# A change to a kernel

A Trainium2 kernel in Tile. Each change is traced through the code before it is run; then its result is given, and at the end why.

## The inputs

From the reference program:

~~~python
D_MODEL = 1024
BATCH = 1
SEQ = 1024
DEPTH = 1
CHUNK = 64
Q_BLOCK = 128
HEAD_DIM = 64
N_RET_HEADS = 8
N_FOX_HEADS = 8
RET_WIDTH = N_RET_HEADS * HEAD_DIM
FOX_WIDTH = N_FOX_HEADS * HEAD_DIM
MIX_WIDTH = RET_WIDTH + FOX_WIDTH
N_MEM = 256
N_XATTN_HEADS = 4
XATTN_HEAD_DIM = D_MODEL // N_XATTN_HEADS
D_FF = -(-8 * D_MODEL // (3 * 256)) * 256
ROPE_BASE = 10000.0
EPS = 1e-6
NEG_INF = -1e30
IN_SIZES = (RET_WIDTH, RET_WIDTH, RET_WIDTH, RET_WIDTH, FOX_WIDTH, FOX_WIDTH, FOX_WIDTH, N_FOX_HEADS)
IN_WIDTH = sum(IN_SIZES)
kernel_name = "hymba_retention_fox_hybrid_block"
_drawn_inputs = setup_inputs
def setup_inputs(seed: int = 0) -> dict:
    key = jax.random.key(seed)
    ks = jax.random.split(key, 24)
    f32 = jnp.float32
    D = D_MODEL
    def w(k, shape, fan_in):
        return jax.random.normal(k, shape, f32) * fan_in ** -0.5
    def gain(k, shape):
        return 1.0 + 0.02 * jax.random.normal(k, shape, f32)
    return {
        "x": jax.random.normal(ks[0], (BATCH, SEQ, D), f32),
        "mem": jax.random.normal(ks[1], (BATCH, N_MEM, D), f32),
        "g_mix": gain(ks[2], (DEPTH, D)),
        "w_in": w(ks[3], (DEPTH, D, IN_WIDTH), D),
        "b_forget": jax.random.uniform(ks[4], (DEPTH, N_FOX_HEADS), f32, 1.0, 4.0),
        "g_ret_out": gain(ks[5], (DEPTH, N_RET_HEADS, HEAD_DIM)),
        "g_fox_q": gain(ks[6], (DEPTH, HEAD_DIM)),
        "g_fox_k": gain(ks[7], (DEPTH, HEAD_DIM)),
        "w_out": w(ks[8], (DEPTH, MIX_WIDTH, D), MIX_WIDTH),
        "g_xattn": gain(ks[9], (DEPTH, D)),
        "w_xq": w(ks[10], (DEPTH, D, D), D),
        "w_xkv": w(ks[11], (DEPTH, D, 2 * D), D),
        "g_mem": gain(ks[12], (DEPTH, D)),
        "g_xq": gain(ks[13], (DEPTH, XATTN_HEAD_DIM)),
        "g_xk": gain(ks[14], (DEPTH, XATTN_HEAD_DIM)),
        "w_xo": w(ks[15], (DEPTH, D, D), D),
        "g_ffn": gain(ks[16], (DEPTH, D)),
        "w_gate": w(ks[17], (DEPTH, D, D_FF), D),
        "w_up": w(ks[18], (DEPTH, D, D_FF), D),
        "w_down": w(ks[19], (DEPTH, D_FF, D), D_FF),
    }
def setup_inputs(seed=0):
    import zlib
    import numpy as np
    out = dict(_drawn_inputs(seed))
    spreads = {}
    factors = {'g_mix': 2.878,
     'g_ret_out': 6.616,
     'g_fox_q': 8.0,
     'g_fox_k': 8.0,
     'g_xattn': 8.0,
     'g_mem': 8.0,
     'g_xq': 8.0,
     'g_xk': 8.0,
     'g_ffn': 11.866}
    for name, (base, spread) in spreads.items():
        noise = np.random.default_rng([zlib.crc32(name.encode()), seed]).standard_normal(out[name].shape)
        drawn = base * np.exp(spread * noise) if base else spread * noise
        out[name] = __import__('jax').numpy.asarray(drawn.astype(out[name].dtype))
    for name, factor in factors.items():
        out[name] = (out[name] * factor).astype(out[name].dtype)
    return out
~~~

## The kernel

This version passes the check below.

~~~python
import math
from contextlib import ExitStack
import numpy as np
import concourse.bacc as bacc
import concourse.bass as bass
import concourse.tile as tile
from concourse import mybir
from concourse.bass_utils import run_bass_kernel_spmd
F32 = mybir.dt.float32
F32R = mybir.dt.float32r
AF = mybir.ActivationFunctionType
ALU = mybir.AluOpType
AX = mybir.AxisListType
PSUM = bass.MemoryType.PSUM
DRAM = bass.MemoryType.DRAM
P = 128
D = 1024
T = 1024
NT = T // P
KC = D // P
HD = 64
NP_ = 4
RW = 512
M = 256
NX = 4
XD = 256
FF = 2816
NF_ = FF // P
ROPE_BASE = 10000.0
CHUNK = 64
EPS = 1e-6
BIG = 3.0e38
def shape_constants():
    i = np.arange(P)
    gam = 1.0 - 2.0 ** (-5.0 - np.arange(8, dtype=np.float64))
    same = (i[:, None] // CHUNK) == (i[None, :] // CHUNK)
    dist = i[None, :] - i[:, None]
    w = np.where(same, gam[:, None, None] ** np.abs(dist), np.where(dist > 0, gam[:, None, None] ** np.maximum(dist, 0), 0.0))
    w = w * gam[:, None, None] ** -(i[None, None, :] + 1.0)
    dmask = w.transpose(1, 0, 2)
    g = (gam[:, None] ** (i[None, :] + 1.0)) * HD ** -0.5
    gq = np.repeat(g.reshape(NP_, 2, 1, P), HD, axis=2).reshape(NP_, P, P).transpose(1, 0, 2)
    kdec = (gam[:, None] ** (P - 1.0 - i[None, :])).T
    cdec = np.repeat((gam ** P).reshape(NP_, 2, 1), HD, axis=2).reshape(NP_, P).T
    inv = np.float32(ROPE_BASE) ** (-np.arange(0, HD, 2, dtype=np.float32) / np.float32(HD))
    ang = (np.arange(T, dtype=np.float32)[:, None] * inv[None, :].astype(np.float32)).astype(np.float32)
    cs = np.stack([np.cos(ang.astype(np.float64)), np.sin(ang.astype(np.float64))], 1)
    cs = cs.reshape(NT, P, 2, HD // 2).transpose(1, 0, 2, 3)
    c = lambda a: np.ascontiguousarray(a.astype(np.float32))
    return {
        "c_ident": c(np.eye(P)),
        "c_dmask": c(dmask),
        "c_gq": c(gq),
        "c_kdec": c(kdec),
        "c_cdec": c(cdec),
        "c_cs": c(cs),
        "c_tri": c(i[:, None] <= i[None, :]),
    }
SLOW = 2.0
SLOW2 = 1.8
SLOW3 = 1.6
class Driver:
    def __init__(self):
        self.now = 0.0
        self.slow = SLOW
        self.threads = []
        self.slots = {}
    def spawn(self, gen, delay=0.0):
        self.threads.append([self.now + delay, None, gen])
    def _step(self, th):
        try:
            v = next(th[2])
        except StopIteration:
            return False
        if callable(v):
            th[1] = v
        else:
            cost, delay = v
            self.now += cost
            th[0], th[1] = self.now + delay * self.slow, None
        return True
    def _ready(self, th):
        return th[0] <= self.now and (th[1] is None or th[1]())
    def run(self, main):
        line = [self.now, None, main]
        while line is not None or self.threads:
            th = next((t for t in self.threads if self._ready(t)), None)
            if th is not None:
                if not self._step(th):
                    self.threads.remove(th)
            elif line is not None and self._ready(line):
                if not self._step(line):
                    line = None
            else:
                self.now += 100.0
                if self.now > 5e6:
                    def where(g):
                        r = []
                        while g is not None:
                            r.append((g.__name__, g.gi_frame.f_lineno if g.gi_frame else None)); g = g.gi_yieldfrom
                        return r
                    for t in self.threads + ([line] if line else []): print(where(t[2]), t[0])
                    raise AssertionError("the chains wait for each other")
    def take(self, tag, n, hold):
        sl = self.slots.setdefault(tag, [0.0] * n)
        yield lambda: min(sl) <= self.now
        sl[sl.index(min(sl))] = self.now + hold
def trace(tc, a, out):
    nc = tc.nc
    ctx = ExitStack()
    drv = Driver()
    def pool(name, bufs=1, side="left", space=None, stack=None):
        kw = dict(name=name, bufs=bufs)
        if space is not None:
            kw["space"] = space
        else:
            kw["side"] = side
        if space != DRAM:
            kw["reuse_waits"] = "tile"
        cm = tc.tile_pool(**kw)
        return (stack or ctx).enter_context(cm)
    mm, act, dve, pol, sp = nc.tensor, nc.scalar, nc.vector, nc.gpsimd, nc.sync
    f32 = lambda t: t.bitcast(F32)
    TR = 109.0
    HOP = 120.0
    act.preload_act_table_set("natural_log_exp_and_others")
    NG = NT // 2
    dram = pool("scratch", space=DRAM)
    o_dram = [dram.tile([KC, P, 2 * P], F32, name=f"o_dram{g}") for g in range(NG)]
    o2_dram = [dram.tile([KC, P, 2 * P], F32, name=f"o2_dram{g}") for g in range(NG)]
    f_dram = dram.tile([8, T], F32, name="f_dram")
    base = pool("base")
    raws = pool("raws", 3)
    ident = base.tile([P, P], F32, name="ident")
    sp.dma_start(ident, a["c_ident"])
    sm = pool("small", 2)
    ps = pool("ps", 1, space=PSUM)
    ps_mm = lambda: ps.tile([P, 512], F32, name="ps_mm", tag="mm", bufs=2)
    ps_s = lambda: ps.tile([P, 512], F32, name="ps_s", tag="s", bufs=3)
    ps_tp = lambda: ps.tile([P, 4, P], F32, name="ps_tp", tag="tp", bufs=2)
    ps_pv = lambda: ps.tile([P, 512], F32, name="ps_pv", tag="pv", bufs=1)
    take_s = lambda hold: drv.take("s", 3, hold)
    take_tp = lambda hold: drv.take("tp", 2, hold)
    wA = pool("wA", 5)
    wB = [None]
    wcount = [0]
    def split_w(raw, shape, wide=False):
        wp = wA
        if wB[0] is not None:
            wp = wA if wcount[0] % 8 < 5 else wB[0]
            wcount[0] += 1
        hi = wp.tile(shape, F32R, name="w_hi", tag="whi")
        lo = wp.tile(shape, F32R, name="w_lo", tag="wlo")
        act.copy(hi, raw)
        dve.tensor_tensor(lo, raw, f32(hi), ALU.subtract)
        return hi, lo
    def load_rows(src, k2, width, segs):
        raw = raws.tile([P, 2, 520 if width > 512 else 512], F32, name="raw", tag="raw")
        v = src[k2 * 2 * P:(k2 + 1) * 2 * P, :].rearrange("(k p) c -> p k c", p=P)
        off = 0
        for c0, m, pitch, n in segs:
            if m == 1:
                sp.dma_start(raw[:, :, off:off + n], v[:, :, c0:c0 + n])
            else:
                s0 = c0 % pitch
                for k in range(2):
                    pieces = v[:, k, c0 - s0:c0 - s0 + m * pitch].rearrange("p (s c) -> p s c", s=m)[:, :, s0:s0 + n]
                    sp.dma_start(raw[:, k, off:off + m * n].rearrange("p (s c) -> p s c", s=m), pieces)
            off += m * n
        return split_w(raw[:, :, :width], [P, 2, width])
    def load_cols(src, c):
        return [load_rows(src[:, c * 512:(c + 1) * 512], k2, 512, [(0, 1, 0, 512)]) for k2 in range(KC // 2)]
    def load_full(src):
        return [load_cols(src, c) for c in range(2)]
    def prod3(o, xh, xl, wh, wl, first, last):
        mm.matmul(o, xh, wh, start=first, stop=False)
        mm.matmul(o, xh, wl, start=False, stop=False)
        mm.matmul(o, xl, wh, start=False, stop=last)
    def gemm(o, x, w, c0, c1):
        xh, xl = x
        for k in range(KC):
            wh, wl = w[k // 2]
            prod3(o, xh[:, k, :], xl[:, k, :], wh[:, k % 2, c0:c1], wl[:, k % 2, c0:c1], k == 0, k == KC - 1)
            yield 3 * (max(c1 - c0, 256) / 2.4 + 2.5), 0.0
    def rstd(ss, n, inv):
        ms = sm.tile([P, 8], F32, name="ms", tag="n_ms", bufs=3)[:, :n]
        y = sm.tile([P, 8], F32, name="y", tag="n_y", bufs=3)[:, :n]
        t = sm.tile([P, 8], F32, name="t", tag="n_t", bufs=3)[:, :n]
        r = sm.tile([P, 8], F32, name="r", tag="n_r", bufs=3)[:, :n]
        dve.tensor_scalar(ms, ss, inv, EPS, ALU.mult, ALU.add)
        act.activation(t, ms, AF.Ln)
        act.activation(y, t, AF.Exp, scale=-0.5)
        dve.tensor_tensor(t, ms, y, ALU.mult)
        dve.scalar_tensor_tensor(t, t, -0.5, y, ALU.mult, ALU.mult)
        dve.scalar_tensor_tensor(r, t, 1.5, y, ALU.add, ALU.mult)
        return r
    def transpose_split(src, n, hi, lo):
        for b in range(0, n, 4):
            yield from take_tp(1800)
            tp = ps_tp()
            for j in range(4):
                mm.transpose(tp[:, j, :], src[:, (b + j) * P:(b + j + 1) * P], ident)
            act.copy(hi[:, b:b + 4, :], tp)
            dve.tensor_tensor(lo[:, b:b + 4, :], tp, f32(hi[:, b:b + 4, :]), ALU.subtract)
            yield 4 * TR, 0.0
    def norm(xt, gbc, xs):
        ss = sm.tile([P, 1], F32, name="ss", tag="ss1")
        act.activation(xs, xt, AF.Square, accum_out=ss)
        r = rstd(ss, 1, 1.0 / D)
        dve.scalar_tensor_tensor(xs, xt, r, gbc, ALU.mult, ALU.mult)
    def bcast(dst, src):
        sp.dma_start(dst, src.unsqueeze(0).to_broadcast([P, D]))
    order = []
    for p in range(NP_):
        order += [("r", p), ("f", p)]
    weights = {}
    def load_chunk(c):
        if c >= len(order):
            return
        kind, p = order[c]
        first, n = (0, 4) if kind == "r" else (4, 3)
        segs = [(first * RW + p * P, n, RW, P)]
        if c == 0:
            segs.append((7 * RW, 1, 0, 8))
        width = n * P + (8 if c == 0 else 0)
        weights[c] = [load_rows(a["w_in"], k2, width, segs) for k2 in range(KC // 2)]
    A = ExitStack()
    hnp = pool("hnT", NT, stack=A)
    X = ExitStack()
    xp = pool("xp", 3, side="right", stack=X)
    gmix = xp.tile([P, D], F32, name="gmix", tag="gmix", bufs=1)
    hnT = []
    def run_now(gen):
        for v in gen:
            if not callable(v):
                drv.now += v[0]
    for t in range(NT):
        xt = xp.tile([P, D], F32, name="xt", tag="xt")
        sp.dma_start(xt, a["x"][t * P:(t + 1) * P, :])
        if t == 0:
            bcast(gmix, a["g_mix"])
        if t == 1:
            load_chunk(0)
        hi = hnp.tile([P, KC, P], F32R, name="hn_hi", tag="hi")
        lo = hnp.tile([P, KC, P], F32R, name="hn_lo", tag="lo")
        xs = xp.tile([P, D], F32, name="xs", tag="xs")
        norm(xt, gmix, xs)
        for b in range(0, KC, 4):
            tp = ps_tp()
            for j in range(4):
                mm.transpose(tp[:, j, :], xs[:, (b + j) * P:(b + j + 1) * P], ident)
            act.copy(hi[:, b:b + 4, :], tp)
            dve.tensor_tensor(lo[:, b:b + 4, :], tp, f32(hi[:, b:b + 4, :]), ALU.subtract)
        hnT.append((hi, lo))
    X.close()
    FX = ExitStack()
    foxp = pool("fox", 1, side="right", stack=FX)
    RT = ExitStack()
    retp = pool("ret", 1, side="right", stack=RT)
    dmask = retp.tile([P, 8, P], F32, name="dmask")
    gqt = retp.tile([P, NP_, P], F32, name="gqt")
    kdec = retp.tile([P, 8], F32, name="kdec")
    cdec = retp.tile([P, NP_], F32, name="cdec")
    cs = retp.tile([P, NT, 2, HD // 2], F32, name="cs")
    gret = retp.tile([P, NP_], F32, name="gret")
    state = [retp.tile([P, P], F32, name=f"state{i}") for i in range(2)]
    tri = retp.tile([P, P], F32, name="tri")
    gqk = base.tile([P, 2], F32, name="gqk")
    bf = retp.tile([P, 8], F32, name="bf")
    ff = retp.tile([P, NT, 8], F32, name="ff")
    sp.dma_start(cs, a["c_cs"])
    sp.dma_start(gqt, a["c_gq"])
    sp.dma_start(dmask, a["c_dmask"])
    sp.dma_start(kdec, a["c_kdec"])
    sp.dma_start(cdec, a["c_cdec"])
    sp.dma_start(gret, a["g_ret_out"].rearrange("(c h) d -> (h d) c", h=2))
    sp.dma_start(tri, a["c_tri"])
    for half in range(2):
        sp.dma_start(gqk[half * HD:(half + 1) * HD, 0:1], a["g_fox_q"].unsqueeze(1))
        sp.dma_start(gqk[half * HD:(half + 1) * HD, 1:2], a["g_fox_k"].unsqueeze(1))
    dve.tensor_scalar(gqk[:, 0:1], gqk[:, 0:1], -(HD ** -0.5), None, ALU.mult)
    sp.dma_start(bf, a["b_forget"].unsqueeze(0).to_broadcast([P, 8]))
    for s in state:
        dve.memset(s, 0.0)
    o_done = [0] * NG
    RG = 2
    def ret_gate(p, g, ro, rg):
        n, nh = RG, 2 * RG
        r3 = lambda x: x.rearrange("p t (h d) -> p (t h) d", d=HD)
        fl = lambda x: x.rearrange("p t c -> p (t c)")
        mu = sm.tile([P, nh], F32, name="mu", tag="mu")
        vs = sm.tile([P, nh], F32, name="vs", tag="vs")
        dve.tensor_reduce(mu, r3(ro), AX.X, ALU.add)
        dve.tensor_scalar(mu, mu, 1.0 / HD, None, ALU.mult)
        pol.tensor_tensor(r3(ro), r3(ro), mu.unsqueeze(2).to_broadcast([P, nh, HD]), ALU.subtract)
        sq = retp.tile([P, n, P], F32, name="sq", tag="sq", bufs=1)
        act.activation(fl(sq), fl(ro), AF.Square)
        dve.tensor_reduce(vs, r3(sq), AX.X, ALU.add)
        r = rstd(vs, nh, 1.0 / HD)
        act.activation(fl(sq), fl(rg), AF.Exp, scale=-1.0)
        act.activation(fl(sq), fl(sq), AF.Ln, bias=1.0)
        act.activation(fl(sq), fl(sq), AF.Exp, scale=-1.0)
        pol.tensor_tensor(fl(rg), fl(rg), fl(sq), ALU.mult)
        pol.tensor_tensor(r3(ro), r3(ro), r.unsqueeze(2).to_broadcast([P, nh, HD]), ALU.mult)
        pol.tensor_tensor(fl(ro), fl(ro), fl(rg), ALU.mult)
        yield 0.0, 9000.0
        yield from take_tp(1500)
        tp = ps_tp()
        for j in range(n):
            mm.transpose(tp[:, j, :], ro[:, j, :], ident)
        ot = retp.tile([P, n, P], F32, name="ret_ot", tag="sq", bufs=1)
        act.activation(ot, tp[:, :n, :], AF.Identity, scale=gret[:, p:p + 1])
        sp.dma_start(o_dram[g][p].rearrange("p (n t) -> p n t", n=n), ot)
        o_done[g] += 1
        yield n * TR, 0.0
    def ret_tile(p, t, v, rot, ro, prev):
        yield lambda: prev[0] == t
        yield from take_tp(1200)
        tp = ps_tp()
        mm.transpose(tp[:, 0, :], rot[:, 0:P], ident)
        mm.transpose(tp[:, 1, :], rot[:, P:2 * P], ident)
        qT = retp.tile([P, P], F32, name="qT", tag="qT", bufs=2)
        kT = retp.tile([P, P], F32, name="kT", tag="kT", bufs=2)
        act.copy(kT, tp[:, 1, :])
        dve.tensor_tensor(qT, tp[:, 0, :], gqt[:, p, :], ALU.mult)
        if t < NT - 1:
            k2 = retp.tile([P, 2, HD], F32, name="k2", tag="k2", bufs=2)
            pol.tensor_tensor(k2, rot[:, P:2 * P].rearrange("p (h d) -> p h d", h=2),
                              kdec[:, 2 * p:2 * p + 2].unsqueeze(2).to_broadcast([P, 2, HD]), ALU.mult)
        yield 2 * TR, 1400.0
        sm_ = retp.tile([P, 2, P], F32, name="sm_", tag="sm_", bufs=2)
        for h in range(2):
            yield from take_s(1100)
            r = slice(h * HD, (h + 1) * HD)
            sT = ps_s()
            mm.matmul(sT[:, :P], kT[r, :], qT[r, :], start=True, stop=True)
            dve.tensor_tensor(sm_[:, h, :], sT[:, :P], dmask[:, 2 * p + h, :], ALU.mult)
            yield 218.0, 0.0
        s = state[p % 2]
        if t < NT - 1:
            yield from take_s(1100)
            kv = ps_s()
            mm.matmul(kv[:, 0:P], k2.rearrange("p h d -> p (h d)"), v, start=True, stop=True)
        yield 218.0, 1300.0
        yield from take_s(1100)
        pv = ps_s()
        if t:
            mm.matmul(pv[:, 0:P], qT, s, start=True, stop=False, skip_group_check=True)
        for h in range(2):
            c = slice(h * HD, (h + 1) * HD)
            mm.matmul(pv[:, c], sm_[:, h, :], v[:, c], start=t == 0, stop=True, skip_group_check=True)
        act.copy(ro[:, t % RG, :], pv[:, 0:P])
        if t < NT - 1:
            for h in range(2):
                r = slice(h * HD, (h + 1) * HD)
                if t:
                    dve.scalar_tensor_tensor(s[r, r], s[r, r], cdec[r, p:p + 1], kv[r, r], ALU.mult, ALU.add)
                else:
                    dve.tensor_copy(s[r, r], kv[r, r])
        prev[0] = t + 1
        yield 650.0, 0.0
    def ret_main(c, p):
        w = weights.pop(c)
        prev = [0]
        for t in range(NT):
            if t % RG == 0:
                ro = retp.tile([P, RG, P], F32, name="ro", tag="ro", bufs=2)
                rg = retp.tile([P, RG, P], F32, name="rg", tag="rg", bufs=2)
            o1 = ps_mm()
            if c == 0:
                o2 = ps_mm()
                yield from gemm(o1[:, :260], hnT[t], w, 0, 260)
                yield from gemm(o2[:, :260], hnT[t], w, 260, 520)
                qk, v_, g_, f_ = o1[:, 0:256], [o1[:, 256:260], o2[:, 0:124]], o2[:, 124:252], o2[:, 252:260]
            else:
                yield from gemm(o1, hnT[t], w, 0, 512)
                qk, v_, g_, f_ = o1[:, 0:256], [o1[:, 256:384]], o1[:, 384:512], None
            v = retp.tile([P, P], F32, name="v", tag="v", bufs=2)
            off = 0
            for piece in v_:
                n = piece.shape[1]
                act.copy(v[:, off:off + n], piece)
                off += n
            act.copy(rg[:, t % RG, :], g_)
            if f_ is not None:
                act.copy(ff[:, t, :], f_)
            ra = retp.tile([P, 4, 2, 32], F32, name="ra", tag="ra", bufs=1)
            rb = retp.tile([P, 4, 2, 32], F32, name="rb", tag="rb")
            bc = lambda i: cs[:, t, i, :].unsqueeze(1).to_broadcast([P, 8, 32])
            m3 = lambda x: x.rearrange("p g s d -> p (g s) d")
            dve.tensor_tensor(m3(ra), qk.rearrange("p (a d) -> p a d", d=32), bc(0), ALU.mult)
            dve.tensor_tensor(m3(rb), qk.rearrange("p (a d) -> p a d", d=32), bc(1), ALU.mult)
            pol.tensor_tensor(ra[:, :, 0, :], ra[:, :, 0, :], rb[:, :, 1, :], ALU.subtract)
            pol.tensor_tensor(ra[:, :, 1, :], ra[:, :, 1, :], rb[:, :, 0, :], ALU.add)
            rot = ra.rearrange("p g s d -> p (g s d)")
            drv.spawn(ret_tile(p, t, v, rot, ro, prev), 2500.0)
            if t % RG == RG - 1:
                def later(p=p, t=t, ro=ro, rg=rg):
                    yield lambda: prev[0] == t + 1
                    yield 0.0, 600.0
                    yield from ret_gate(p, t // RG, ro, rg)
                drv.spawn(later())
            if t == 1:
                load_chunk(c + 1)
    def forget_cumsum():
        z = ff.rearrange("p t h -> p (t h)")
        az = foxp.tile([P, NT * 8], F32, name="az")
        lf = foxp.tile([P, NT, 8], F32, name="lf")
        dve.tensor_tensor(ff, ff, bf.unsqueeze(1).to_broadcast([P, NT, 8]), ALU.add)
        dve.scalar_tensor_tensor(az, z, -1.0, z, ALU.mult, ALU.max)
        act.activation(az, az, AF.Exp, scale=-1.0)
        act.activation(az, az, AF.Ln, bias=1.0)
        dve.scalar_tensor_tensor(lf.rearrange("p t h -> p (t h)"), z, 0.0, az, ALU.min, ALU.subtract)
        yield 0.0, 3500.0
        frow = foxp.tile([8, T], F32, name="frow", tag="s_sb", bufs=4)
        for b in range(2):
            yield from take_s(2000)
            fp = ps_s()
            for t in range(4):
                mm.matmul(fp[:8, t * P:(t + 1) * P], lf[:, b * 4 + t, :], tri, start=True, stop=True)
            for t in range(4):
                c = (b * 4 + t) * P
                if c == 0:
                    dve.tensor_copy(frow[:, 0:P], fp[:8, 0:P])
                else:
                    dve.tensor_scalar(frow[:, c:c + P], fp[:8, t * P:(t + 1) * P], frow[:, c - 1:c], None, ALU.add)
            yield 4 * 218.0, 0.0
        sp.dma_start(f_dram, frow)
        f_ready[0] = True
    f_ready = [False]
    S_CUTS = {1: [1], 2: [2], 3: [3], 4: [4], 5: [3, 2], 6: [3, 3], 7: [4, 3], 8: [4, 4]}
    tok = {"s_sb": 2, "pv": 1}
    def fox_group(p, g, h, qa, qb, kst, vst, fb):
        yield lambda: tok["s_sb"] > 0
        tok["s_sb"] -= 1
        ptiles = []
        for i in range(2):
            qt = 2 * g + i
            n = qt + 1
            s_sb = foxp.tile([P, T], F32, name="s_sb", tag="s_sb", bufs=4)
            fd = foxp.tile([P, P], F32, name="fd", tag="fd", bufs=2)
            pol.affine_select(fd, fb[:, h, qt * P:(qt + 1) * P], [[-1, P]], ALU.is_ge, 1.0e30, base=0, channel_multiplier=1)
            mins = sm.tile([P, 4], F32, name="mins", tag="mins")
            nm = 0
            b0 = 0
            for nb in S_CUTS[n]:
                w = nb * P
                yield from take_s(1800)
                sps = ps_s()
                ks = kst[:, h, b0 * P:b0 * P + w]
                mm.matmul(sps[:, :w], qa[:, i, h, :], ks, start=True, stop=False)
                mm.matmul(sps[:, :w], qb[:, i, h, :], ks, start=False, stop=True)
                parts = []
                if b0 + nb == n:
                    if nb > 1:
                        parts.append((0, w - P, fb[:, h, b0 * P:b0 * P + w - P]))
                    parts.append((w - P, w, fd))
                else:
                    parts.append((0, w, fb[:, h, b0 * P:b0 * P + w]))
                for c0, c1, bias in parts:
                    dve.tensor_tensor_reduce(s_sb[:, b0 * P + c0:b0 * P + c1], sps[:, c0:c1], bias, 1.0,
                                             BIG if nm == 0 else mins[:, nm - 1:nm], ALU.add, ALU.min, mins[:, nm:nm + 1])
                    nm += 1
                b0 += nb
                yield 2 * max(w, 256) / 2.4, 0.0
            sums = sm.tile([P, 2], F32, name="sums", tag="sums")
            act.activation(s_sb[:, :n * P], s_sb[:, :n * P], AF.Exp, bias=mins[:, nm - 1:nm], scale=-1.0, accum_out=sums[:, 0:1])
            dve.reciprocal(sums[:, 1:2], sums[:, 0:1])
            act.activation(s_sb[:, :n * P], s_sb[:, :n * P], AF.Identity, scale=sums[:, 1:2])
            ptiles.append(s_sb)
        yield 0.0, 1500.0 + n * 350.0 + SLACK
        yield lambda: tok["pv"] > 0
        tok["pv"] -= 1
        pv = ps_pv()
        nj = 2 * g + 2
        blocks = []
        def transposes(jb):
            yield from take_tp(1500)
            tp = ps_tp()
            nu = 0
            for j in (jb, jb + 1):
                for i in range(2):
                    if j <= 2 * g + i:
                        mm.transpose(tp[:, nu, :], ptiles[i][:, j * P:(j + 1) * P], ident)
                        nu += 1
            ph = foxp.tile([P, 4, P], F32R, name="p_hi", tag="p_hi", bufs=2)
            pl = foxp.tile([P, 4, P], F32R, name="p_lo", tag="p_lo", bufs=2)
            act.copy(ph[:, :nu, :], tp[:, :nu, :])
            dve.tensor_tensor(pl[:, :nu, :], tp[:, :nu, :], f32(ph[:, :nu, :]), ALU.subtract)
            yield nu * TR, 0.0
            blocks.append((jb, ph, pl, nu, drv.now + 1500.0 + SLACK))
        def products():
            jb, ph, pl, nu, at = blocks.pop(0)
            yield lambda: drv.now >= at
            for j, u0, cols in ((jb, 0, slice(0, 256)), (jb + 1, 2, slice(0, 256) if nu == 4 else slice(P, 256))):
                u1 = min(u0 + 2, nu)
                last = j == nj - 1
                mm.matmul(pv[:, cols], vst[:, h, j, :], ph[:, u0:u1, :], start=j == 0, stop=False, skip_group_check=True)
                mm.matmul(pv[:, cols], vst[:, h, j, :], pl[:, u0:u1, :], start=False, stop=last, skip_group_check=True)
            yield 4 * TR, 0.0
        for jb in range(0, nj, 2):
            yield from transposes(jb)
            if len(blocks) == 2:
                yield from products()
        tok["s_sb"] += 1
        while blocks:
            yield from products()
        mine, other = slice(h * HD, (h + 1) * HD), slice((1 - h) * HD, (2 - h) * HD)
        ot = foxp.tile([P, 256], F32, name="fox_ot", tag="fox_ot", bufs=2)
        act.copy(ot[mine, :], pv[other, :256])
        dve.tensor_tensor(ot[mine, :], pv[mine, :256], ot[mine, :], ALU.add)
        sp.dma_start(o_dram[g][NP_ + p, mine, :], ot[mine, :])
        o_done[g] += 1
        yield 0.0, 1200.0
        tok["pv"] += 1
    SLACK = 800.0
    fox_left = [0]
    def fox_main(c, p):
        w = weights.pop(c)
        yield lambda: fox_left[0] == 0
        fox_left[0] = 2
        kst = foxp.tile([P, 2, T], F32R, name="kst", tag="kst", bufs=1)
        vst = foxp.tile([P, 2, NT, P], F32R, name="vst", tag="vst", bufs=1)
        fb = foxp.tile([P, 2, T], F32, name="fb", tag="fb", bufs=1)
        fb_loaded = [False]
        def load_fb():
            yield lambda: f_ready[0]
            sp.dma_start(fb.rearrange("p h t -> p (h t)"),
                         f_dram[2 * p:2 * p + 2, :].rearrange("h t -> (h t)").unsqueeze(0).to_broadcast([P, 2 * T]))
            yield 0.0, 5500.0 if p == 0 else 0.0
            fb_loaded[0] = True
        drv.spawn(load_fb())
        parts = {}
        def worker(h):
            for g in range(NG):
                yield lambda: g in parts and fb_loaded[0]
                yield from fox_group(p, g, h, *parts[g], kst, vst, fb)
            fox_left[0] -= 1
        def prep(g, dups):
            yield 0.0, 3000.0
            qa = foxp.tile([P, 2, 2, P], F32R, name="qa", tag="qa", bufs=2)
            qb = foxp.tile([P, 2, 2, P], F32R, name="qb", tag="qb", bufs=2)
            for i in range(2):
                t = 2 * g + i
                yield from take_tp(2200)
                tp = ps_tp()
                for j in range(4):
                    mm.transpose(tp[:, j, :], dups[i][:, j, :, :].rearrange("p b d -> p (b d)"), ident)
                kt = kst[:, :, t * P:(t + 1) * P]
                act.activation(qa[:, i], tp[:, 0:2, :], AF.Identity, scale=gqk[:, 0:1])
                act.activation(kt, tp[:, 2:4, :], AF.Identity, scale=gqk[:, 1:2])
                dve.scalar_tensor_tensor(qb[:, i], tp[:, 0:2, :], gqk[:, 0:1], f32(qa[:, i]), ALU.mult, ALU.subtract)
                dve.scalar_tensor_tensor(kt[HD:P], tp[HD:P, 2:4, :], gqk[HD:P, 1:2], f32(kt[HD:P]), ALU.mult, ALU.subtract)
                yield 4 * TR, 0.0
            yield 0.0, 1600.0 + SLACK
            parts[g] = (qa, qb)
        drv.spawn(worker(0))
        drv.spawn(worker(1))
        for g in range(NG):
            yield lambda: g < 2 or o_fox[(p, g - 2)] == 2 if False else True
            fqk = foxp.tile([P, 2, 256], F32, name="fqk", tag="fqk", bufs=1)
            for i in range(2):
                t = 2 * g + i
                o = ps_mm()
                yield from gemm(o[:, :384], hnT[t], w, 0, 384)
                act.copy(fqk[:, i, :], o[:, 0:256])
                for h in range(2):
                    vh = vst[:, h, t, h * HD:(h + 1) * HD]
                    vl = vst[:, h, t, (1 - h) * HD:(2 - h) * HD]
                    vo = o[:, 256 + h * HD:256 + (h + 1) * HD]
                    act.copy(vh, vo)
                    dve.tensor_tensor(vl, vo, f32(vh), ALU.subtract)
            if g == 0:
                load_chunk(c + 1)
            ss = sm.tile([P, 8], F32, name="ss8", tag="ss8")
            dups = [foxp.tile([P, 4, 2, HD], F32, name="dup", tag="dup", bufs=2) for _ in range(2)]
            sq = dups[0].rearrange("p a b d -> p (a b d)")
            act.activation(sq, fqk.rearrange("p i c -> p (i c)"), AF.Square)
            dve.tensor_reduce(ss, sq.rearrange("p (a d) -> p a d", d=HD), AX.X, ALU.add)
            r = rstd(ss, 8, 1.0 / HD)
            for i in range(2):
                pol.tensor_tensor(dups[i],
                                  fqk[:, i, :].rearrange("p (a d) -> p a d", d=HD).unsqueeze(2).to_broadcast([P, 4, 2, HD]),
                                  r[:, 4 * i:4 * i + 4].unsqueeze(2).unsqueeze(3).to_broadcast([P, 4, 2, HD]), ALU.mult)
            drv.spawn(prep(g, dups))
    XA = ExitStack()
    st = {}
    def conv(src, t):
        ot = st["of"].tile([P, KC, P], F32, name="of", tag="of")
        sp.dma_start(ot, src[t // 2][:, :, (t % 2) * P:(t % 2 + 1) * P].rearrange("k p t -> p k t"))
        hi = st["cv"].tile([P, KC, P], F32R, name="cv_hi", tag="hi", bufs=2)
        lo = st["cv"].tile([P, KC, P], F32R, name="cv_lo", tag="lo", bufs=2)
        act.copy(hi, ot)
        dve.tensor_tensor(lo, ot, f32(hi), ALU.subtract)
        return hi, lo
    def out_proj(src, done, need, load, resid, after):
        h = st["h"]
        nxt = {}
        w = None
        for t in range(NT + 1):
            if t < NT:
                g = t // 2
                yield lambda: done[g] == need
                nxt[t] = conv(src, t)
                if w is None:
                    w = load()
                if t == 0:
                    continue
            x = nxt.pop(t - 1)
            res = resid(t - 1)
            for c in range(2):
                o = ps_mm()
                yield from gemm(o, x, w[c], 0, 512)
                cols = slice(c * 512, (c + 1) * 512)
                dve.tensor_tensor(h[t - 1][:, cols], o, res[:, cols], ALU.add)
            after(t - 1)
    def wout_main():
        wB[0] = pool("wB", 3)
        hp = pool("h", 1)
        st["cvx"] = ExitStack()
        st["cv"] = pool("conv", 2, stack=st["cvx"])
        st["h"] = [hp.tile([P, D], F32, name=f"h{t}") for t in range(NT)]
        B1 = ExitStack()
        st["of"] = pool("of", 2, stack=B1)
        def resid(t):
            sp.dma_start(st["h"][t], a["x"][t * P:(t + 1) * P, :])
            return st["h"][t]
        yield from out_proj(o_dram, o_done, 3 * NP_, lambda: load_full(a["w_out"]), resid, lambda t: None)
        B1.close()
        FX.close()
    def kv_main():
        st["xs"] = pool("xs", 1, stack=st["cvx"])
        kvp = pool("kv", 1, side="right", stack=XA)
        st["kT"] = kT_hi, kT_lo = [kvp.tile([P, NX, 2, M], F32R, name=n) for n in ("kT_hi", "kT_lo")]
        st["v"] = v_hi, v_lo = [kvp.tile([P, 2, D], F32R, name=n) for n in ("v_hi", "v_lo")]
        st["gx"] = gx = kvp.tile([P, 2, 2], F32, name="gx")
        Mx = ExitStack()
        mp = pool("mem", 2, stack=Mx)
        gmem = mp.tile([P, D], F32, name="gmem", tag="gmem", bufs=1)
        bcast(gmem, a["g_mem"])
        sp.dma_start(gx[:, :, 0], a["g_xq"].rearrange("(c p) -> p c", p=P))
        sp.dma_start(gx[:, :, 1], a["g_xk"].rearrange("(c p) -> p c", p=P))
        dve.tensor_scalar(gx[:, :, 0], gx[:, :, 0], XD ** -0.5, None, ALU.mult)
        memT = []
        done = [0]
        def mem_T(t):
            mt = mp.tile([P, D], F32, name="mt", tag="mt", bufs=1)
            sp.dma_start(mt, a["mem"][t * P:(t + 1) * P, :])
            hi = mp.tile([P, KC, P], F32R, name="mem_hi", tag="hi", bufs=2)
            lo = mp.tile([P, KC, P], F32R, name="mem_lo", tag="lo", bufs=2)
            memT.append((hi, lo))
            ms = mp.tile([P, D], F32, name="ms", tag="ms", bufs=1)
            norm(mt, gmem, ms)
            yield 0.0, 4000.0
            yield from transpose_split(ms, KC, hi, lo)
            done[0] += 1
        def mem_all():
            for t in range(2):
                yield from mem_T(t)
        drv.spawn(mem_all())
        h = st["h"]
        gxa = st["xs"].tile([P, D], F32, name="gxa", tag="gbc", bufs=1)
        bcast(gxa, a["g_xattn"])
        hn = st["hn"] = {}
        def x_norm(t):
            hi = st["cv"].tile([P, KC, P], F32R, name="cv_hi", tag="hi", bufs=2)
            lo = st["cv"].tile([P, KC, P], F32R, name="cv_lo", tag="lo", bufs=2)
            xs = st["xs"].tile([P, D], F32, name="xs", tag="xs", bufs=1)
            norm(h[t], gxa, xs)
            yield 0.0, 4500.0
            yield from transpose_split(xs, KC, hi, lo)
            hn[t] = (hi, lo)
        def first_two():
            yield from x_norm(0)
            yield 0.0, 2000.0
            yield from x_norm(1)
        st["x_norm"] = x_norm
        drv.spawn(first_two(), 12000.0)
        knl = [0]
        def k_heads(c, t, kn):
            yield 0.0, 4000.0
            yield from take_tp(2500)
            tp = ps_tp()
            for h_ in range(2):
                for half in range(2):
                    mm.transpose(tp[:, half * 2 + h_, :], kn[:, h_, half * P:(half + 1) * P], ident)
            for half in range(2):
                src = tp[:, half * 2:half * 2 + 2, :]
                dh = kT_hi[:, 2 * c:2 * c + 2, half, t * P:(t + 1) * P]
                dl = kT_lo[:, 2 * c:2 * c + 2, half, t * P:(t + 1) * P]
                act.activation(dh, src, AF.Identity, scale=gx[:, half, 1:2])
                dve.scalar_tensor_tensor(dl, src, gx[:, half, 1:2], f32(dh), ALU.mult, ALU.subtract)
            knl[0] += 1
            yield 4 * TR, 0.0
        ws = {0: load_cols(a["w_xkv"], 0)}
        for c in range(4):
            w = ws.pop(c)
            for t in range(2):
                yield lambda: done[0] > t
                o = ps_mm()
                yield from gemm(o, memT[t], w, 0, 512)
                if t == 0:
                    if c < 3:
                        ws[c + 1] = load_cols(a["w_xkv"], c + 1)
                    else:
                        st["w_xq"] = load_full(a["w_xq"])
                if c >= 2:
                    vh = v_hi[:, t, (c - 2) * 512:(c - 1) * 512]
                    act.copy(vh, o)
                    dve.tensor_tensor(v_lo[:, t, (c - 2) * 512:(c - 1) * 512], o, f32(vh), ALU.subtract)
                else:
                    kn = mp.tile([P, 2, XD], F32, name="kn", tag="kn", bufs=2)
                    kq = mp.tile([P, 2, XD], F32, name="kq", tag="kq", bufs=1)
                    ss = sm.tile([P, 2], F32, name="ss2", tag="ss2")
                    act.copy(kn.rearrange("p a b -> p (a b)"), o)
                    act.activation(kq, kn, AF.Square)
                    dve.tensor_reduce(ss, kq, AX.X, ALU.add)
                    r = rstd(ss, 2, 1.0 / XD)
                    dve.tensor_tensor(kn, kn, r.unsqueeze(2).to_broadcast([P, 2, XD]), ALU.mult)
                    drv.spawn(k_heads(c, t, kn))
        yield lambda: knl[0] == 4
        Mx.close()
    o2_done = [0] * NG
    def xattn_main():
        w = st.pop("w_xq")
        hn, gx = st["hn"], st["gx"]
        kT_hi, kT_lo = st["kT"]
        v_hi, v_lo = st["v"]
        xap = pool("xa", 1, side="right", stack=XA)
        qtok = [2]
        qts = {}
        def q_heads(t, qn):
            yield 0.0, 2800.0
            yield lambda: qtok[0] > 0
            qtok[0] -= 1
            qh = xap.tile([P, 2, NX, P], F32R, name="qh", tag="qh", bufs=2)
            ql = xap.tile([P, 2, NX, P], F32R, name="ql", tag="ql", bufs=2)
            for half in range(2):
                yield from take_tp(1900)
                tp = ps_tp()
                for x in range(NX):
                    mm.transpose(tp[:, x, :], qn[:, x, half * P:(half + 1) * P], ident)
                act.activation(qh[:, half], tp, AF.Identity, scale=gx[:, half, 0:1])
                dve.scalar_tensor_tensor(ql[:, half], tp, gx[:, half, 0:1], f32(qh[:, half]), ALU.mult, ALU.subtract)
                yield 4 * TR, 0.0
            yield 0.0, 2000.0
            qts[t] = (qh, ql)
        def attend():
            for g in range(NG):
                for x2 in range(2):
                    ph = xap.tile([P, 2, 2, 256], F32R, name="xp_hi", tag="xp_hi", bufs=1)
                    pl = xap.tile([P, 2, 2, 256], F32R, name="xp_lo", tag="xp_lo", bufs=1)
                    pts = []
                    for i in range(2):
                        yield lambda: 2 * g + i in qts
                        qh, ql = qts[2 * g + i]
                        yield from take_s(2600)
                        sps = ps_s()
                        for y in range(2):
                            x = 2 * x2 + y
                            o = sps[:, y * M:(y + 1) * M]
                            for half in range(2):
                                prod3(o, qh[:, half, x, :], ql[:, half, x, :], kT_hi[:, x, half, :], kT_lo[:, x, half, :], half == 0, half == 1)
                            yield 6 * TR, 0.0
                        if x2 == 1:
                            qtok[0] += 1
                        mx = sm.tile([P, 2], F32, name="mx", tag="mx")
                        sums = sm.tile([P, 4], F32, name="xsums", tag="xsums")
                        dve.tensor_reduce(mx, sps.rearrange("p (y m) -> p y m", y=2), AX.X, ALU.max, negate=True)
                        pt = xap.tile([P, 2, M], F32, name="pt", tag="pt", bufs=2)
                        for y in range(2):
                            act.activation(pt[:, y, :], sps[:, y * M:(y + 1) * M], AF.Exp, bias=mx[:, y:y + 1], accum_out=sums[:, y:y + 1])
                        dve.reciprocal(sums[:, 2:4], sums[:, 0:2])
                        for y in range(2):
                            dve.tensor_scalar(pt[:, y, :], pt[:, y, :], sums[:, 2 + y:3 + y], None, ALU.mult)
                        pts.append((pt, drv.now + 3500.0))
                    for i in range(2):
                        pt, at = pts[i]
                        yield lambda: drv.now >= at
                        yield from take_tp(1800)
                        tp = ps_tp()
                        for y in range(2):
                            for mc in range(2):
                                mm.transpose(tp[:, y * 2 + mc, :], pt[:, y, mc * P:(mc + 1) * P], ident)
                        cols = slice(i * P, (i + 1) * P)
                        t4 = tp.rearrange("p (y m) t -> p y m t", y=2)
                        act.copy(ph[:, :, :, cols], t4)
                        dve.tensor_tensor(pl[:, :, :, cols], t4, f32(ph[:, :, :, cols]), ALU.subtract)
                        yield 4 * TR, 0.0
                    yield 0.0, 2000.0
                    for y in range(2):
                        x = 2 * x2 + y
                        yield from drv.take("pv", 1, 3200)
                        pv = ps_pv()
                        for half in range(2):
                            c = x * XD + half * P
                            o = pv[:, half * 256:(half + 1) * 256]
                            for mc in range(2):
                                wh, wl = v_hi[:, mc, c:c + P], v_lo[:, mc, c:c + P]
                                mm.matmul(o, wh, ph[:, y, mc, :], start=mc == 0, stop=False)
                                mm.matmul(o, wh, pl[:, y, mc, :], start=False, stop=False)
                                mm.matmul(o, wl, ph[:, y, mc, :], start=False, stop=mc == 1)
                            yield 6 * TR, 0.0
                        ot = xap.tile([P, 2, 256], F32, name="x_ot", tag="x_ot", bufs=2)
                        act.copy(ot.rearrange("p a b -> p (a b)"), pv)
                        sp.dma_start(o2_dram[g][2 * x:2 * x + 2].rearrange("k p t -> p k t"), ot)
                        o2_done[g] += 1
        drv.spawn(attend())
        for t in range(NT):
            yield lambda: t in hn
            x = hn.pop(t)
            qn = xap.tile([P, NX, XD], F32, name="qn", tag="qn", bufs=1)
            qsq = xap.tile([P, XD], F32, name="qsq", tag="qsq", bufs=1)
            ss = sm.tile([P, 4], F32, name="ss4", tag="ss4")
            for c in range(2):
                o = ps_mm()
                yield from gemm(o, x, w[c], 0, 512)
                act.copy(qn[:, 2 * c:2 * c + 2, :].rearrange("p a b -> p (a b)"), o)
                for y in range(2):
                    act.activation(qsq, o[:, y * XD:(y + 1) * XD], AF.Square, accum_out=ss[:, 2 * c + y:2 * c + y + 1])
            r = rstd(ss, 4, 1.0 / XD)
            dve.tensor_tensor(qn, qn, r.unsqueeze(2).to_broadcast([P, NX, XD]), ALU.mult)
            drv.spawn(q_heads(t, qn))
            if t + 2 < NT:
                drv.spawn(st["x_norm"](t + 2))
            if t == NT - 2:
                st["w_xo"] = load_full(a["w_xo"])
    def xo_main():
        w = st.pop("w_xo")
        h = st["h"]
        B3 = ExitStack()
        st["of"] = pool("of3", 1, stack=B3)
        gff = st["xs"].tile([P, D], F32, name="gff", tag="gbc", bufs=1)
        bcast(gff, a["g_ffn"])
        f_done = st["f_done"] = [0]
        def f_norm(t):
            xs = st["xs"].tile([P, D], F32, name="xs", tag="xs", bufs=1)
            norm(h[t], gff, xs)
            yield 0.0, 4500.0
            cols = slice((t % 4) * P, (t % 4 + 1) * P)
            yield lambda: "fh" in st
            yield from transpose_split(xs, KC, st["fh"][t // 4][:, :, cols], st["fl"][t // 4][:, :, cols])
            f_done[0] += 1
            yield 0.0, 2000.0
        def opened():
            yield lambda: all(n == NX for n in o2_done)
            XA.close()
            hn3 = pool("hn3", 1, side="right")
            st["fh"] = [hn3.tile([P, KC, 512], F32R, name=f"fh{i}") for i in range(2)]
            st["fl"] = [hn3.tile([P, KC, 512], F32R, name=f"fl{i}") for i in range(2)]
        drv.spawn(opened())
        yield from out_proj(o2_dram, o2_done, NX, lambda: w, lambda t: h[t], lambda t: drv.spawn(f_norm(t)))
        st["B3"] = B3
    GROUP = 2
    def load_gu(src, f):
        raw = raws.tile([P, KC, P], F32, name="raw", tag="raw")
        sp.dma_start(raw, src[:, f * P:(f + 1) * P].rearrange("(k p) c -> p k c", p=P))
        return split_w(raw, [P, KC, P])
    def load_down(f):
        raw = raws.tile([P, D], F32, name="raw", tag="raw")
        sp.dma_start(raw, a["w_down"][f * P:(f + 1) * P, :])
        return split_w(raw, [P, D])
    def ffn_main():
        h, f_done = st["h"], st["f_done"]
        ws = {f: (load_gu(a["w_gate"], f), load_gu(a["w_up"], f)) for f in range(GROUP)}
        yield lambda: f_done[0] >= 4
        fh, fl_ = st["fh"], st["fl"]
        ap_ = [None]
        dn = [0]
        def gate_up(f, half, aT):
            o = []
            for wt, get in zip(ws[f], (ps_s, ps_mm)):
                q = get()
                for k in range(KC):
                    prod3(q, wt[0][:, k, :], wt[1][:, k, :], fh[half][:, k, :], fl_[half][:, k, :], k == 0, k == KC - 1)
                    yield 650.0, 0.0
                o.append(q)
            if ap_[0] is None:
                yield lambda: f_done[0] >= NT
                st["B3"].close()
                st["cvx"].close()
                ap_[0] = pool("aT", 1)
            if not aT:
                aT.extend(ap_[0].tile([P, T], F32R, name=f"a_{x}", tag=f"a_{x}", bufs=3) for x in ("hi", "lo"))
            ah, al = aT
            s = ap_[0].tile([P, 512], F32, name="sg", tag="sg", bufs=2)
            act.activation(s, o[0], AF.Silu)
            dve.tensor_tensor(s, o[1], s, ALU.mult)
            cols = slice(half * 512, (half + 1) * 512)
            act.copy(ah[:, cols], s)
            dve.tensor_tensor(al[:, cols], s, f32(ah[:, cols]), ALU.subtract)
        def down(fs, aT, wd, last):
            for t in range(NT):
                for c in range(2):
                    dn[0] += 1
                    q = ps_pv() if dn[0] % 3 == 0 else ps_tp().rearrange("p a b -> p (a b)")
                    cols = slice(c * 512, (c + 1) * 512)
                    rows = slice(t * P, (t + 1) * P)
                    for n, f in enumerate(fs):
                        prod3(q, aT[n][0][:, rows], aT[n][1][:, rows], wd[n][0][:, cols], wd[n][1][:, cols], n == 0, n == len(fs) - 1)
                        yield 650.0, 0.0
                    dve.tensor_tensor(h[t][:, cols], h[t][:, cols], q, ALU.add)
                    if last:
                        sp.dma_start(out[t * P:(t + 1) * P, cols], h[t][:, cols])
        pending = None
        for f0 in range(0, NF_, GROUP):
            fs = list(range(f0, min(f0 + GROUP, NF_)))
            aT = [[] for _ in fs]
            if f0 == 0:
                for half in range(2):
                    for n, f in enumerate(fs):
                        yield from gate_up(f, half, aT[n])
            else:
                for n, f in enumerate(fs):
                    ws[f] = (load_gu(a["w_gate"], f), load_gu(a["w_up"], f))
                    for half in range(2):
                        yield from gate_up(f, half, aT[n])
                    if n == 0 and pending:
                        yield from down(*pending, False)
                        pending = None
            wd = [load_down(f) for f in fs]
            pending = (fs, aT, wd)
        yield from down(*pending, True)
    def mixing():
        for c, (kind, p) in enumerate(order):
            yield from (ret_main if kind == "r" else fox_main)(c, p)
            if c == 0:
                drv.spawn(forget_cumsum())
            if c == len(order) - 2:
                drv.slow = SLOW2
        A.close()
    def whole():
        yield from mixing()
        yield lambda: all(n >= 8 for n in o_done) or True
        RT.close()
        yield from wout_main()
        drv.slow = SLOW3
        yield from kv_main()
        yield from xattn_main()
        yield from xo_main()
        yield from ffn_main()
    with tc.manual_schedule(engines={mybir.EngineType.PE}):
        drv.run(whole())
    ctx.close()
NAMES = ["x", "mem", "g_mix", "w_in", "b_forget", "g_ret_out", "g_fox_q", "g_fox_k", "w_out", "g_xattn", "w_xq",
         "w_xkv", "g_mem", "g_xq", "g_xk", "w_xo", "g_ffn", "w_gate", "w_up", "w_down"]
def build(shapes):
    nc = bacc.Bacc("TRN2", target_bir_lowering=False, num_devices=1)
    a = {n: nc.dram_tensor(n, list(s), F32, kind="ExternalInput").ap() for n, s in shapes.items()}
    out = nc.dram_tensor("out", [T, D], F32, kind="ExternalOutput").ap()
    with tile.TileContext(nc) as tc:
        trace(tc, a, out)
    return nc
def arrays(inputs):
    m = {n: np.ascontiguousarray(np.asarray(inputs[n])[0]) for n in NAMES}
    m.update(shape_constants())
    return m
def kernel(**inputs):
    m = arrays(inputs)
    nc = build({n: v.shape for n, v in m.items()})
    r = run_bass_kernel_spmd(nc, [m], core_ids=[0])
    return r.results[0]["out"].reshape(1, T, D)
~~~

## The check

Each version is built for the chip and then run in the instruction-level simulator with its race detector on. The run must end, and the outputs must be finite and agree with the reference within bounds. A version can fail by a data race, a semaphore race, a deadlock, NaN or inf, wrong values, a read of memory that it has not written, or a refusal by the build. The simulator fills memory that was never written with NaN and refuses most reads of bytes that still belong to an earlier tile. Tile gives a tile its slot at its first write; tiles of one tag take their slots in the order in which the code first writes them, while other ready work may be reordered; a deadlock over slots is found when the kernel is built. The race detector takes semaphore waits and drains, with what follows from them, as order. Queue order serves between TensorE's matmuls and transposes, except in the row-tile case below; on another engine it does not order a compute instruction's write after an earlier compute instruction's read, whatever the distance. It also counts as data races, when nothing orders them, two engines on one PSUM bank and 32-partition quadrant, reads included; two matmuls from different row tiles of one tiling mode into one bank and quadrant; and two Pool instructions in which different Q7 cores both read or both write the same 16 partitions, the cores being counted from each operand's start partition. A wait on an engine's compute instruction covers its earlier compute instructions. Most reads of SBUF or PSUM bytes last written under another tensor's name are refused, padding included.

## Change 1, to the kernel above

~~~diff
--- before.py
+++ after.py
@@ -57,6 +57,16 @@
         "c_tri": c(i[:, None] <= i[None, :]),
     }
 SLOW = 2.0
+HOLD = 1.0
+NS = 2
+NTP = 3
+PREP = 3000.0
+RET1 = 2500.0
+RET2 = 1400.0
+RET3 = 1300.0
+GATE = 9000.0
+SLACK = 800.0
+SMAX = 1500.0
 SLOW2 = 1.8
 SLOW3 = 1.6
 class Driver:
@@ -104,7 +114,7 @@
     def take(self, tag, n, hold):
         sl = self.slots.setdefault(tag, [0.0] * n)
         yield lambda: min(sl) <= self.now
-        sl[sl.index(min(sl))] = self.now + hold
+        sl[sl.index(min(sl))] = self.now + hold * HOLD
 def trace(tc, a, out):
     nc = tc.nc
     ctx = ExitStack()
@@ -136,11 +146,11 @@
     sm = pool("small", 2)
     ps = pool("ps", 1, space=PSUM)
     ps_mm = lambda: ps.tile([P, 512], F32, name="ps_mm", tag="mm", bufs=2)
-    ps_s = lambda: ps.tile([P, 512], F32, name="ps_s", tag="s", bufs=3)
-    ps_tp = lambda: ps.tile([P, 4, P], F32, name="ps_tp", tag="tp", bufs=2)
+    ps_s = lambda: ps.tile([P, 512], F32, name="ps_s", tag="s", bufs=NS)
+    ps_tp = lambda: ps.tile([P, 4, P], F32, name="ps_tp", tag="tp", bufs=NTP)
     ps_pv = lambda: ps.tile([P, 512], F32, name="ps_pv", tag="pv", bufs=1)
-    take_s = lambda hold: drv.take("s", 3, hold)
-    take_tp = lambda hold: drv.take("tp", 2, hold)
+    take_s = lambda hold: drv.take("s", NS, hold)
+    take_tp = lambda hold: drv.take("tp", NTP, hold)
     wA = pool("wA", 5)
     wB = [None]
     wcount = [0]
@@ -303,7 +313,7 @@
         pol.tensor_tensor(fl(rg), fl(rg), fl(sq), ALU.mult)
         pol.tensor_tensor(r3(ro), r3(ro), r.unsqueeze(2).to_broadcast([P, nh, HD]), ALU.mult)
         pol.tensor_tensor(fl(ro), fl(ro), fl(rg), ALU.mult)
-        yield 0.0, 9000.0
+        yield 0.0, GATE
         yield from take_tp(1500)
         tp = ps_tp()
         for j in range(n):
@@ -327,7 +337,7 @@
             k2 = retp.tile([P, 2, HD], F32, name="k2", tag="k2", bufs=2)
             pol.tensor_tensor(k2, rot[:, P:2 * P].rearrange("p (h d) -> p h d", h=2),
                               kdec[:, 2 * p:2 * p + 2].unsqueeze(2).to_broadcast([P, 2, HD]), ALU.mult)
-        yield 2 * TR, 1400.0
+        yield 2 * TR, RET2
         sm_ = retp.tile([P, 2, P], F32, name="sm_", tag="sm_", bufs=2)
         for h in range(2):
             yield from take_s(1100)
@@ -341,7 +351,7 @@
             yield from take_s(1100)
             kv = ps_s()
             mm.matmul(kv[:, 0:P], k2.rearrange("p h d -> p (h d)"), v, start=True, stop=True)
-        yield 218.0, 1300.0
+        yield 218.0, RET3
         yield from take_s(1100)
         pv = ps_s()
         if t:
@@ -393,7 +403,7 @@
             pol.tensor_tensor(ra[:, :, 0, :], ra[:, :, 0, :], rb[:, :, 1, :], ALU.subtract)
             pol.tensor_tensor(ra[:, :, 1, :], ra[:, :, 1, :], rb[:, :, 0, :], ALU.add)
             rot = ra.rearrange("p g s d -> p (g s d)")
-            drv.spawn(ret_tile(p, t, v, rot, ro, prev), 2500.0)
+            drv.spawn(ret_tile(p, t, v, rot, ro, prev), RET1)
             if t % RG == RG - 1:
                 def later(p=p, t=t, ro=ro, rg=rg):
                     yield lambda: prev[0] == t + 1
@@ -468,7 +478,7 @@
             dve.reciprocal(sums[:, 1:2], sums[:, 0:1])
             act.activation(s_sb[:, :n * P], s_sb[:, :n * P], AF.Identity, scale=sums[:, 1:2])
             ptiles.append(s_sb)
-        yield 0.0, 1500.0 + n * 350.0 + SLACK
+        yield 0.0, SMAX + n * 350.0 + SLACK
         yield lambda: tok["pv"] > 0
         tok["pv"] -= 1
         pv = ps_pv()
@@ -513,7 +523,6 @@
         o_done[g] += 1
         yield 0.0, 1200.0
         tok["pv"] += 1
-    SLACK = 800.0
     fox_left = [0]
     def fox_main(c, p):
         w = weights.pop(c)
@@ -537,7 +546,7 @@
                 yield from fox_group(p, g, h, *parts[g], kst, vst, fb)
             fox_left[0] -= 1
         def prep(g, dups):
-            yield 0.0, 3000.0
+            yield 0.0, PREP
             qa = foxp.tile([P, 2, 2, P], F32R, name="qa", tag="qa", bufs=2)
             qb = foxp.tile([P, 2, 2, P], F32R, name="qb", tag="qb", bufs=2)
             for i in range(2):
~~~

### Trace

1. Hunks in diff order.
 - New module constants: `HOLD`, `NS`, `NTP`, `PREP`, `RET1`–`RET3`, `GATE`, `SLACK`, `SMAX`.
 - `take`: hold is multiplied by `HOLD` = 1.0.
 - PSUM tag `s`: bufs 3 → 2. Tag `tp`: 2 → 3. `take_s` and `take_tp` follow them.
 - Gate delay 9000, `ret_tile` delays 1400 and 1300, spawn delay 2500, softmax 1500, prep 3000: literals become names.
 - `SLACK` moves from `trace` to module level.

2. Names and values. Every new constant equals the literal it replaces, and `SLACK` stays 800.0. No local in `trace` shadows the new names, so `fox_group` and `prep` resolve them as globals. Only the tag counts change behaviour.

3. Banks. `mm` 2 + `s` 2 + `tp` 3 + `pv` 1 = 8, and each tile is 2 KiB per partition. PSUM has 8 banks, so it fits.

4. Do two `s` slots suffice for tiles live at once? The one tile in the mixing phase held across other takes is `kv`: written before `yield 218.0, RET3`, read only after `pv = ps_s()`. Only one `ret_tile` runs at a time (`prev[0] == t`), and every other `s` tile there has its reads emitted in the step that writes it. One slot for `kv` and one circulating suffice, and the pool hands out free slots.

5. Does the smaller `s` model shift the TensorE order? `tc.manual_schedule(engines={...PE})` with the driver fixes TensorE order as emitted. In `ret_tile`, the takes for sT0, sT1 and kv hold 1100 each, and sT0 and sT1 cost 218 each. With three slots kv is taken 436 after sT0. With two it waits until sT0 + 1100. Each tile's chain is longer, while the main line keeps emitting GEMM steps.

6. What may not fall behind? In `ret_main`, `v` has `bufs=2`. v(t+2) cannot be written until v(t) is released, and its last readers are the pv(t) matmuls. For `c == 0` each tile holds both `mm` slots, `o1` and `o2`, and `act.copy(v[:, off:off + n], piece)` reads both: `o1[:, 256:260]` and `o2[:, 0:124]`. So both `mm` slots of tile t+2 stay held until pv(t) has run, and the first matmul of o1(t+3) needs one of them. Hence pv(t) must be emitted before GEMM step 16(t+3)+1.

7. Numbers for c = 0. A step costs 3·(260/2.4 + 2.5) = 332.5, with 16 steps per tile. `now` starts at 0, as the prelude charges nothing. Delays are doubled by `SLOW`; the spawn delay is not.

8. The old version, as a check.
 - rt0 is spawned at 5320 and ready at 7820. It runs at 7980, after step 24. Its transposes end at 8198, with wake-up at 10998.
 - Step 33 ends at 11190.5. sT0, sT1 and kv follow at once, to 11844.5, with wake-up at 14444.5. Steps 34–41 end at 14504.5, then pv0.
 - The following periods take 9 + 8 = 17 steps, so pv0…pv5 come after steps 41, 58, 75, 92, 109, 126.
 - The limits are steps 49, 65, 81, 97, 113, and 129 for the first fox GEMM. All are met, narrowly, which agrees with a version that passes.

9. The new version, first trip.
 - sT0 is at 11190.5, so its slot is free at 12290.5. sT1 ends at 11626.5.
 - kv must wait. Steps 34 and 35 bring `now` to 12291.5; kv ends at 12509.5, with wake-up at 15109.5.
 - Steps 36–43 end at 15169.5. pv0 comes after step 43, below 49. `now` is then 15819.5.

10. Second trip. rt1's transposes end at 16037.5, wake-up 18837.5. Nine steps, 44–52, reach 19030. sT0 and sT1 end at 19466. The free slot comes at 20130; steps 53–54 reach 20131. kv ends at 20349, wake-up 22949. Steps 55–62 reach 23009. pv1 comes after step 62, below 65. `now` is 23659. The period is now 9 + 2 + 8 = 19 steps.

11. Third trip. rt2's transposes end at 23877, wake-up 26677. Steps 63–71 reach 26869.5. sT0 and sT1 end at 27305.5. The slot is free at 27969.5; steps 72–73 reach 27970.5. kv ends at 28188.5, wake-up 30788.5. Seven steps reach only 30516, so steps 74–81 are emitted, to 30848.5, and pv2 follows step 81. The gate thread wakes at 24859 at no cost and sleeps to 42859, so it does not change this.

12. Step 81 is the first step of tile 5: steps 65–80 are tile 4, and resuming from step 80 emits the evacuations of tile 4 and then o1(5). Is there another way out?
 - o1(5) needs an `mm` slot. o1(4) and o2(4) hold both, since each has a `v` copy pending.
 - v(4) needs a slot of tag `v`, held by v(2) and v(3).
 - v(2) is released by the pv(2) matmuls, behind o1(5) on TensorE. v(3) is released later still.
 - ScalarE reordering does not help, because no `v` slot exists.
 The cycle is o1(5) → copy v(4) → pv(2) → o1(5).

13. Later trips are no better: pv3 would come after step 100 against a limit of 97.

14. Remaining places. `tp` with three banks only relaxes waits. `ffn_main` uses one `s` tile at a time. Score matmuls from row tiles 0 and 64 that share a bank through slot reuse are separated by the VectorE read of the first tile, which the reuse must await. No race is seen.

15. Weighing. The slot cycle is fixed by the driver's own arithmetic, not by chance in the schedule, and the same arithmetic lets the earlier version through. It rests on TensorE keeping emitted order, which the manual schedule is for. The forecast is a deadlock over slots found at build.

Verdict before the run: it deadlocks (chance of passing: 7 in 100).

### Result

The version deadlocked.

~~~text
DeadlockException: Deadlock detected!
Tile w_hi_559 (needed by I-561, InstTensorCopy from kernel.py::164) is waiting for a slot of tag 'whi' of pool 'wA' (bufs=5); all of that tag's slots are held by w_hi_130, w_hi_138, w_hi_146, w_hi_154, w_hi_552.
Tile raw_1272 (needed by I-1273, InstDMACopy from kernel.py::178) is waiting for a slot of tag 'raw' (without tag= or offset=, a tile's tag is its name) of pool 'raws' (bufs=3); all of that tag's slots are held by raw_556, raw_563, raw_570.
Tile v_835 (needed by I-836, InstTensorCopy from kernel.py::392) is waiting for a slot of tag 'v' (without tag= or offset=, a tile's tag is its name) of pool 'ret' (bufs=2); all of that tag's slots are held by v_653, v_739.
Tile ps_mm_846 (needed by I-848, InstMatmult from kernel.py::186) is waiting for a slot of tag 'mm' of pool 'ps' (bufs=2); all of that tag's slots are held by ps_mm_752, ps_mm_753.
If the tiles on a line above must be live at the same time, raise bufs= for their tag or give some of them another tag.
  line 969, in kernel: nc = build({n: v.shape for n, v in m.items()})
  line 960, in build: with tile.TileContext(nc) as tc:
~~~

## Trying a fix

Steps 11 and 12 found this: `v_835` waits on `v_653` and `v_739`, while `ps_mm_846` waits on `ps_mm_752` and `ps_mm_753`. `NS = 2` set it off. The `whi` and `raw` lines are likely consequences. The repair must bound the main line's lead, including step 8's fox limit.

~~~diff
--- before.py
+++ after.py
@@ -413,4 +413,5 @@
             if t == 1:
                 load_chunk(c + 1)
+            yield lambda: prev[0] >= t - 1
     def forget_cumsum():
         z = ff.rearrange("p t h -> p (t h)")
~~~

Before o1(t+1), `prev[0] >= t - 1` guarantees that pv(t-2) is emitted, so v(t) gets a slot; after the last tile pv5 precedes the fox GEMM. The wait cannot cycle: `ret_tile` threads never wait for the main line, and idle time advances `now`. PSUM stays at eight banks, and SBUF is unchanged. The remaining risk is another driver-timed order in the later fox phases, where two `s` slots are shared; three `tp` slots ease that. Chance of passing: 82 in 100.

The patched version passed the check.

The run confirms that bounding the main line's lead cures the slot cycle; the patched version was not run on a chip. `NS = 2`, `NTP = 3` and the named delays stay. What it gives up is some freedom of the main line: in retention chunks after chunk 0, where a tile holds one `mm` slot, the wait asks for pv(t-2) one tile earlier than that cycle requires. No run tested the wait after the last tile alone.

## Why change 1 failed

The deciding rule comes from the code's order: where TensorE keeps emitted order, the matmuls that free a slot must be emitted before any matmul that cannot start until that slot is free. The driver's clock alone kept that order; no line of `ret_main` waited for it. The original kernel was protected by its literal 3 for `s`, which let `kv` follow sT0 and sT1 at once.

On a chip. The build stops while the instructions are being ordered, so no program exists and nothing reaches a chip.

The trace in hindsight. Steps 11 and 12 decided it, and what they conclude holds: pv2 follows step 81, the first step of tile 5. Two steps hold false words.

Step 2: "Every new constant equals the literal it replaces" is false for `NS` (2 for 3) and `NTP` (3 for 2).

Step 11: the gate thread "sleeps to 42859" is false. It is due at 24859 but runs after step 65, at 24874.5, and sleeps to 42874.5; the count of steps is unaffected.

The recount confirms 332.5 per step, the limits 49, 65, 81, 97, and pv0 and pv1 after 43 and 62. The result bears out that TensorE keeps the driver's order. The messages do not show step 13's pv3, because the cycle of step 12 stops the ordering before it; step 14's finding of no race agrees with the pass of the patched version.

To carry over. When a change shifts the emission of matmuls in a hand-ordered TensorE stream, as a cut in the slots of a tag with modelled holds does, recount after how many GEMM steps each consumer is emitted, and compare that with the step at which the next tile needs a slot which only that consumer frees.
